# A change to a kernel

A Trainium2 kernel in raw Bass. Each change is traced through the code before it is run; then its result is given, and at the end why.

## The inputs

From the reference program:

~~~python
D_MODEL = 1024
BATCH = 1
SEQ = 1024
DEPTH = 2
DEC_BATCH = 8
DEC_SEQ = 4
PAST_LEN = 512
PAGE_SIZE = 128
HEAD_DIM = 128
N_MIXERS = 2
DIL_GROUPS = ((128, 1), (512, 4), (2048, 16))
N_GROUPS = len(DIL_GROUPS)
HEADS_PER_GROUP = 4
N_HEADS_A = N_GROUPS * HEADS_PER_GROUP
WIDTH_A_QKV = N_HEADS_A * HEAD_DIM
WIDTH_A_OUT = HEADS_PER_GROUP * HEAD_DIM
N_MEM = 256
MEM_HEADS = 4
WIDTH_MEM = MEM_HEADS * HEAD_DIM
N_HEADS_B = 8
WIDTH_B = N_HEADS_B * HEAD_DIM
CONV_W = 4
CHUNK = 64
BRANCH_A = WIDTH_A_OUT + WIDTH_MEM
BRANCH_B = WIDTH_B + WIDTH_MEM
IN_A = 3 * WIDTH_A_QKV + WIDTH_MEM + BRANCH_A
IN_B = 3 * WIDTH_B + 2 * N_HEADS_B + WIDTH_MEM + BRANCH_B
N_LAYERS_A = (DEPTH + 1) // 2
N_LAYERS_B = DEPTH // 2
N_BUCKETS = 32
MAX_EXACT = N_BUCKETS // 2
MAX_DIST = 2048
EPS = 1e-6
NEG = -1e30
SCALE = HEAD_DIM ** -0.5
kernel_name = 'dilated_swa_gated_delta_hybrid_step'
_drawn_inputs = setup_inputs
def setup_inputs(seed: int = 0) -> dict:
    key = jax.random.key(seed)
    ks = iter(jax.random.split(key, 32))
    def nrm(shape, scale):
        return jax.random.normal(next(ks), shape, jnp.float32) * scale
    def win(g):
        return (N_LAYERS_A, DEC_BATCH, min(DIL_GROUPS[g][0], PAST_LEN), HEADS_PER_GROUP, HEAD_DIM)
    mem_shape = (DEPTH, DEC_BATCH, N_MEM, MEM_HEADS, HEAD_DIM)
    dt = jnp.exp(jax.random.uniform(next(ks), (N_LAYERS_B, N_HEADS_B), jnp.float32,
                                    math.log(1e-3), math.log(1e-1)))
    return {
        'x_prompt': nrm((BATCH, SEQ, D_MODEL), 1.0),
        'x_sample': nrm((DEC_BATCH, DEC_SEQ, D_MODEL), 1.0),
        'cache_win_k0': nrm(win(0), 1.0),
        'cache_win_v0': nrm(win(0), 1.0),
        'cache_win_k1': nrm(win(1), 1.0),
        'cache_win_v1': nrm(win(1), 1.0),
        'cache_win_k2': nrm(win(2), 1.0),
        'cache_win_v2': nrm(win(2), 1.0),
        'state_conv': nrm((N_LAYERS_B, DEC_BATCH, CONV_W - 1, 3 * WIDTH_B), 1.0),
        'state_delta': nrm((N_LAYERS_B, DEC_BATCH, N_HEADS_B, HEAD_DIM, HEAD_DIM), 0.1),
        'cache_mem_k': nrm(mem_shape, 1.0),
        'cache_mem_v': nrm(mem_shape, 1.0),
        'mem_prompt': nrm((BATCH, N_MEM, D_MODEL), 1.0),
        'norm_w': 1.0 + nrm((DEPTH, D_MODEL), 0.02),
        'final_norm_w': 1.0 + nrm((D_MODEL,), 0.02),
        'rel_bias': nrm((N_BUCKETS, N_HEADS_A), 0.5),
        'w_in_a': nrm((N_LAYERS_A, D_MODEL, IN_A), D_MODEL ** -0.5),
        'w_out_a': nrm((N_LAYERS_A, BRANCH_A, D_MODEL), BRANCH_A ** -0.5),
        'w_in_b': nrm((N_LAYERS_B, D_MODEL, IN_B), D_MODEL ** -0.5),
        'conv_w': nrm((N_LAYERS_B, CONV_W, 3 * WIDTH_B), CONV_W ** -0.5),
        'a_log': jnp.log(jax.random.uniform(next(ks), (N_LAYERS_B, N_HEADS_B), jnp.float32, 1.0, 16.0)),
        'dt_bias': jnp.log(jnp.expm1(dt)),
        'o_norm_w': 1.0 + nrm((N_LAYERS_B, HEAD_DIM), 0.02),
        'w_out_b': nrm((N_LAYERS_B, BRANCH_B, D_MODEL), BRANCH_B ** -0.5),
        'w_mem_kv': nrm((DEPTH, D_MODEL, 2 * WIDTH_MEM), D_MODEL ** -0.5),
    }
def setup_inputs(seed=0):
    import zlib
    import numpy as np
    out = dict(_drawn_inputs(seed))
    spreads = {}
    factors = {}
    for name, (base, spread) in spreads.items():
        noise = np.random.default_rng([zlib.crc32(name.encode()), seed]).standard_normal(out[name].shape)
        drawn = base * np.exp(spread * noise) if base else spread * noise
        out[name] = jnp.asarray(drawn.astype(out[name].dtype))
    for name, factor in factors.items():
        out[name] = (out[name] * factor).astype(out[name].dtype)
    return out
~~~

## The kernel

This version passes the check below. Parts that the changes do not touch are left out, as marked.

~~~python
import math
from contextlib import ExitStack
import numpy as np
import concourse.bass as bass
from concourse import mybir
from concourse.alu_op_type import AluOpType as ALU
F32 = mybir.dt.float32
ACT = mybir.ActivationFunctionType
AX = mybir.AxisListType.X
P = 128
D = 1024
KD = D // P
SEQ = 1024
NT = SEQ // P
NB, DT = 8, 4
NS = NB * DT
TOK = SEQ + NS
E = 128
H = 4
GROUPS = ((128, 1), (512, 4), (2048, 16))
PAST = 512
QKV_A = 3 * H * E
HB = 8
# ... lines 24 to 31 left out
PART = TOK // 3
TAIL = SEQ - 2 * PART
RING = 4
# ... lines 35 to 48 left out
    for g, (win, dil) in enumerate(GROUPS):
# ... lines 50 to 85 left out
def after(eng, sem, value):
    if not isinstance(value, int) or value > 0:
        eng.wait_ge(sem, value)
# ... lines 89 to 95 left out
class Ring:
    def __init__(self, nc, tile, block_of):
        self.slots, self.block_of, self.begun = tile, block_of, 0
        self.loaded = [nc.alloc_semaphore(f"weights_loaded{i}") for i in range(RING)]
        self.used = nc.alloc_semaphore("weights_used")
    def load(self, sp, end):
        for b in range(self.begun, end):
            after(sp, self.used, b - RING + 1)
            sp.dma_start(self.slots[:, b % RING, :, :],
                         self.block_of(b).rearrange("(k p) c -> p k c", p=P)).then_inc(self.loaded[b % RING], 16)
        self.begun = max(self.begun, end)
    def wait(self, pe, b):
        pe.wait_ge(self.loaded[b % RING], 16 * (b // RING + 1))
def build(nc, ins, outs):
# ... lines 110 to 115 left out
    x1 = dram("x1", [TOK, D])
# ... lines 117 to 119 left out
    part = dram("part", [2, SEQ, OW])
    size = 52900
    sb = nc.alloc_sbuf_tensor("arena", [P, size], F32)
    at = [0]
    def take(*shape, rows=P):
        n = int(np.prod(shape))
        v = sb[0:rows, at[0]:at[0] + n]
        at[0] += n
        assert at[0] <= size, at
        if len(shape) == 2:
            v = v.rearrange("p (a b) -> p a b", b=shape[1])
        elif len(shape) == 3:
            v = v.rearrange("p (a b c) -> p a b c", b=shape[1], c=shape[2])
        return v
# ... lines 134 to 136 left out
    hT_at = at[0]
    hT = take(KD, TOK)
    brT = take(12, TOK)
# ... lines 140 to 144 left out
    B2 = B1 + 3 * HB
# ... lines 146 to 150 left out
            c = 3 * QKV_A + (0, H * E, 2 * H * E)[i] + h * E
        return w_in_a[0][:, c:c + P]
    def gate_cols(s, i):
# ... lines 154 to 162 stand in the diff
            return w_mem[0][:, b * P:(b + 1) * P]
        if b < BM:
            return block_cols((b - B0) // 3, (b - B0) % 3)
        if b < B1:
            return w_mem[1][:, (b - BM) * P:(b - BM + 1) * P]
        if b < B2:
            c = (b - B1) % 3 * WB + (b - B1) // 3 * P
            return w_in_b[0][:, c:c + P]
        return gate_cols(*M_BLOCKS[b - B2])
    ring = Ring(nc, take(RING, KD, P), weight_block)
    mkT_at = at[0]
    mkT = take(2 * H, NMEM)
    mv = take(4, H * E)
    qs_at = at[0]
    qs, ks, vs = take(3, P), take(3, P), take(3, P)
    qms = take(P)
    zs = take(12, NS)
# ... lines 180 to 183 left out
    rbase = at[0]
    bank = [nc.alloc_psum_tensor(f"bank{i}", [P, 512], F32) for i in range(8)]
# ... lines 186 to 195 left out
    def phase_over():
        nc.clear_and_free_semaphores(list(phase_sems))
        phase_sems.clear()
        nc.all_engine_barrier()
    at[0] = rbase
    qkv = take(2, 3, TOK)
# ... lines 202 to 215 left out
    wo_a = sb[:, rbase:rbase + 8 * D].rearrange("p (k c) -> p k c", c=D)
# ... lines 217 to 219 left out
    def copy_cache(pool, src, dst, n, drop):
        for b in range(0, NB, 2):
            pool.dma_start(dst[0, b:b + 2, 0:n - drop].rearrange("b t h e -> b (t h e)"),
                           src[0, b:b + 2, drop:n].rearrange("b t h e -> b (t h e)")).then_inc(copies, 16)
# ... lines 224 to 239 left out
    at[0] = rbase
# ... lines 241 to 256 left out
    def mem_rows_out(sp, l):
        for dst, src in ((p_mk, mk_tok), (p_mv, mv)):
            sp.dma_start(dst[l, 0].rearrange("(c p) h e -> p c (h e)", p=P),
                         src[:, 2 * l:2 * l + 2, :]).then_inc(mem_out, 16)
# ... lines 261 to 265 left out
    def tables_in(pool):
# ... lines 267 to 269 left out
        for h in range(H):
            pool.dma_start(bias_s[h * NS:(h + 1) * NS].rearrange("p g c -> p (g c)"),
                           sampb[h].unsqueeze(0).to_broadcast([NB, DT, 6 * P])).then_inc(tab_in, 16)
# ... lines 273 to 280 left out
    with nc.Block() as block:
        @block.sync
        def _(sp):
# ... lines 284 to 291 left out
            sp.dma_start(wb, norm_w[0].unsqueeze(0).to_broadcast([P, D])).then_inc(w_in, 16)
# ... lines 293 to 313 left out
        def _(pe):
            def turn(b):
                pe.wait_ge(mem_ev, b + 1)
                after(pe, mem_tev, b)
                src = mkT[:, b, :] if b < 4 else vT_m[:, b % 2]
# ... lines 319 to 366 left out
        def _(act):
            def rooted(n):
# ... lines 369 to 372 left out
                nc.scalar.activation(stat[0:r, 16 + n:17 + n], stat[0:r, n:n + 1], ACT.Sqrt,
                                     scale=1.0 / D, bias=epsc[0:r]).then_inc(root, 1)
# ... lines 375 to 473 left out
    hT_words = sb[:, hT_at:hT_at + KD * TOK]
    ring_words = ring.slots.rearrange("p a b c -> p (a b c)")
# ... lines 476 to 497 left out
    q_of = [lambda g: qs[:, g, :], lambda g: qms]
    single = [[SETS[a][0][tiles[a][m[0]][1]][2] is not None for m in in_set[a]] for a in range(2)]
    Z_at = rbase + 10240
    Z_small = [sb[:, Z_at + i * NB * P:Z_at + (i + 1) * NB * P].rearrange("p (n c) -> p n c", c=P) for i in range(2)]
    Z_mem = sb[:, Z_at + 2 * NB * P:Z_at + 4 * NB * P].rearrange("p (n c) -> p n c", c=P)
    upper = brT[:, 8:12, :].rearrange("p a b -> p (a b)")
    Z_wide = upper[:, 0:NS * P].rearrange("p (n c) -> p n c", c=P)
    Z = [[Z_small[0], Z_wide, Z_small[1]], [Z_mem[:, 0:NB, :], Z_mem[:, NB:2 * NB, :]]]
    def spread(a, g):
        v = Z[a][g]
        own_cols = [[P + 1, NS], [NS, H]] if single[a][g] else [[P + DT, NB], [NS, H], [1, DT]]
        return bass.AP(v.tensor, v.offset, [v.ap[0]] + own_cols)
    def gathered(a, g, x):
        x = x.rearrange("p (h b t) -> p b h t", h=H, t=DT)
        return x if not single[a][g] else bass.AP(x.tensor, x.offset, [x.ap[0], [1, NS], [NS, H]])
    ENT = (14, 14, 16, 12)
    EBASE = (0, 14, 28, 44, 56)
    def permuted(v, g, u):
        if g != 1:
            return v[:, u * P:(u + 1) * P]
        o = 512 * (u // 4) + u % 4
        return v[:, o:o + 4 * P - 3:4]
    wide = lambda g, u: g == 3 or (g == 0 and u > 0) or (g == 1 and u >= 4)
    kprev = lambda g, u: u - 1 if g == 0 else u - 4
    m1_ev, m1_tr, m1_tev = (sem(f"mem1_{n}") for n in ("read", "turned", "turned_read"))
    (pj_done, pj_read, sc_done, sc_read, mx_done, p_done, p_norm, t_done, t_read, pv_done, o_read,
     og_out, og_in, comb_w, comb_e, comb_o) = (sem(n) for n in (
         "piece_done", "piece_read", "scores_done", "scores_read", "max_done", "probs_done", "probs_normed",
# ... lines 526 to 538 left out
    with nc.Block() as block:
        @block.sync
        def _(sp):
            ring.load(sp, B0 + 6)
            for s in range(NSTAGE):
                h, g = s // 4, s % 4
                e0 = EBASE[g] + 56 * h
                if g < 3:
                    sp.wait_ge(t_read, e0 + (6, 6, 8)[g])
                    for src, dst in ((ktok, (pk0, pk1, pk2)[g]), (vtok, (pv0, pv1, pv2)[g])):
                        d = dst[0, 0, :, h, :]
                        if g == 0:
                            sp.dma_start(d, src[:, NT - 1, :]).then_inc(kv_out, 16)
                        elif g == 1:
                            sp.dma_start(d.rearrange("(i r) e -> i r e", r=4), src[:, 4:8, :]).then_inc(kv_out, 16)
                        else:
                            for r in range(2):
                                sp.dma_start(d.rearrange("(i a r) e -> r i a e", a=8, r=2)[r],
                                             src[64 * r:64 * r + 64, :, :]).then_inc(kv_out, 16)
                if s + 2 < NSTAGE:
                    ring.load(sp, B0 + 3 * (s + 3))
                elif s + 2 == NSTAGE:
                    ring.load(sp, BM + RING)
# ... lines 562 to 580 left out
            for b in range(RING):
                for n in range(4 * b, 4 * b + 4):
                    sp.dma_start(home(n), cache_source(n)).then_inc(ldp[n], 16)
                ring.load(sp, BM + RING + b + 1)
# ... lines 585 to 587 left out
        def _(pe):
            def piece(s, j, ks=range(KD)):
# ... lines 590 to 595 left out
                for k in ks:
                    m = nc.tensor.matmul(bank[part_][:, 0:PART], ring.slots[:, (B0 + b) % RING, k, :],
# ... lines 598 to 604 left out
            def mem_block(b):
                ring.wait(pe, BM + b)
                after(pe, m1_ev, b - 1)
                for k in range(KD):
                    m = nc.tensor.matmul(bank[b % 2][:, 0:NMEM], ring.slots[:, (BM + b) % RING, k, :], memT[:, k, :, :],
                                         start=k == 0, stop=k == KD - 1)
                m.then_inc(ring.used, 1)
            def mem_turn(b):
                pe.wait_ge(m1_ev, b + 1)
                after(pe, m1_tev, b)
                src = mkT[:, H + b, :] if b < 4 else vT_m[:, b % 2]
                for c in range(2):
                    m = nc.tensor.transpose(bank[2][:, c * P:(c + 1) * P], src[:, c * P:(c + 1) * P], ident)
                m.then_inc(m1_tr, 1)
            def turn(e, pairs):
                after(pe, t_read, e - 1)
                for c, src in pairs:
                    m = nc.tensor.transpose(tB[e % 2][:, c * P:(c + 1) * P], src, ident)
                m.then_inc(t_done, 1)
            def scores(s, u):
                g, x = s % 4, unit(s, u)
                q = permuted(qkv[:, s % 2, 0], g if g < 3 else 0, u)
                after(pe, sc_read, x - 1)
                if g == 3:
                    k, c = mkT[:, s // 4, :], 0
                elif wide(g, u):
                    c = 0
                    o = (u - 1) * P if g == 0 else u % 4
                    k = qkv[:, s % 2, 1, o:o + 256] if g == 0 else qkv[:, s % 2, 1, o:o + 1021:4]
                else:
                    c, k = P, permuted(qkv[:, s % 2, 1], g, u)
                nc.tensor.matmul(sB[x % 2][:, c:256], q, k, start=True, stop=True).then_inc(sc_done, 1)
            def turn_probs(s, u):
                g, x, h = s % 4, unit(s, u), s // 4
                e = EBASE[g] + 56 * h + ENT[g] - (8 if g < 3 else 12) + u
# ... lines 640 to 643 left out
                cs = (0, 1) if wide(g, u) else (1,)
                turn(e, [(c, pr[:, x % 2, c * P:(c + 1) * P]) for c in cs])
            def values(s, u):
                g, x, h = s % 4, unit(s, u), s // 4
                e = EBASE[g] + 56 * h + ENT[g] - (8 if g < 3 else 12) + u
                cs = (0, 1) if wide(g, u) else (1,)
                pe.wait_ge(t_read, e + 1)
                after(pe, o_read, x)
                for c in cs:
                    w = pT[:, x % 2, c * P:(c + 1) * P]
                    if g == 3:
                        m = nc.tensor.matmul(oB[:, 0:P], mv[:, c, h * E:(h + 1) * E], w,
                                             start=c == cs[0], stop=c == 1)
                    else:
                        m = nc.tensor.matmul(oB[:, 0:P], w, vtok[:, kprev(g, u) if c == 0 else u, :],
                                             start=c == cs[0], stop=c == 1)
# ... lines 660 to 663 left out
            for s in range(NSTAGE):
                h, g = s // 4, s % 4
                pe.wait_ge(pj_read, 9 * (s + 1))
                if g < 3:
                    e = EBASE[g] + 56 * h
                    for t in range(4):
                        beside(s, PARTS[max(t - 2, 0):max(t - 1, 0)])
                        turn(e + t, [(c, permuted(qkv[:, s % 2, 2], g, 2 * t + c)) for c in range(2)])
                    for t, us in enumerate(((6, 7), (4, 5)) if g == 0 else ((4, 5), (6, 7)) if g == 1 else
                                           ((0, 1), (2, 3), (4, 5), (6, 7))):
                        beside(s, PARTS[t + 2:t + 3])
                        turn(e + 4 + t, [(c, permuted(qkv[:, s % 2, 1], g, us[c])) for c in range(2)])
# ... lines 676 to 697 left out
        def _(act):
            def piece(s, j):
# ... lines 700 to 706 left out
                if part_ < 2:
                    act.wait_ge(pj_done, 2 * b + part_ + 1)
                else:
                    act.wait_ge(ring.used, B0 + b + 1)
                n = PART if part_ < 2 else TAIL
                src, dst = bank[part_][:, 0:n], qkv[:, s % 2, i, part_ * PART:part_ * PART + n]
                if g == 2:
                    src = src.rearrange("e (i r) -> e i r", r=16)
                    dst = qkv[:, s % 2, i, 0:SEQ].rearrange("e (r i) -> e i r", r=16)[:, part_ * PART // 16:
                                                                                         (part_ * PART + n) // 16]
                m = nc.scalar.activation(dst, src, f)
                if part_ == 2:
                    if g < 3:
                        dst = (qs, ks, vs)[i][:, g, h * NS:(h + 1) * NS]
                    else:
                        dst = (qms[:, h * NS:(h + 1) * NS], zs[:, h, :], zs[:, H + h, :])[i]
                    m = nc.scalar.activation(dst, bank[2][:, TAIL:PART], f)
# ... lines 724 to 759 left out
        def _(dve):
# ... lines 761 to 824 left out
            for s in range(NSTAGE):
# ... lines 826 to 859 left out
                if g == 3:
                    for t in range(4):
                        e = EBASE[3] + 56 * h + 8 + t
                        dve.wait_ge(t_done, e + 1)
                        nc.vector.tensor_tensor(brT[:, h, t * 256:(t + 1) * 256], tB[e % 2][:, 0:256],
                                                qkv[:, s % 2, 1, t * 256:(t + 1) * 256], ALU.mult).then_inc(t_read, 1)
# ... lines 866 to 892 left out
    at[0] = rbase + 8 * D
    xs = take(2, D)
    assert at[0] == Z_at
    at[0] = Z_at + 4 * NB * P
# ... lines 897 to 913 left out
        _, g, ts = SETS[a][0][c]
# ... lines 915 to 945 left out
    with nc.Block() as block:
        @block.sync
        def _(sp):
            def load(n):
                x, last, _ = home_of[n]
                if last is not None:
                    pa, pi, pkv = loads[last]
                    if pkv == 0:
                        sp.wait_ge(ktd, turns[("key", pa, pi)] + 1)
                    else:
                        sp.wait_ge(vd, nth[(pa, pi)] + 1)
                elif x >= 7:
                    sp.wait_ge(ktd, turns[("key", *order[NPRE - 1])] + 1)
                sp.dma_start(home(n), cache_source(n)).then_inc(ldc[x], 16)
# ... lines 960 to 975 left out
        def _(pool):
# ... lines 977 to 985 left out
            pool.dma_start(wb, norm_w[1].unsqueeze(0).to_broadcast([P, D])).then_inc(w_in, 16)
# ... lines 987 to 993 left out
            for src, dsts in ((kn, (sk0, sk1, sk2)), (vn, (sv0, sv1, sv2))):
                for g in range(3):
                    m = dsts[g].shape[2]
                    for h in range(H):
                        pool.dma_start(dsts[g][0, :, m - DT:m, h, :], src[g][h * NS:(h + 1) * NS, :]).then_inc(outd, 16)
# ... lines 999 to 1156 left out
        def _(act):
            def squared(n):
# ... lines 1159 to 1164 left out
                nc.scalar.activation(stat[0:r, 16 + n:17 + n], stat[0:r, n:n + 1], ACT.Sqrt,
                                     scale=1.0 / D, bias=epsc[0:r]).then_inc(root, 1)
# ... lines 1167 to 1202 left out
        def _(dve):
# ... lines 1204 to 1251 left out
            def probs_spread(a):
                for part_ in range(2 - a):
# ... lines 1254 to 1257 left out
                    for k in range(n):
                        src = b[:, k * P:(k + 1) * P]
                        x = 4 * part_ + k
                        if a:
                            nc.vector.tensor_copy(spread(1, x), gathered(1, x, src)).then_inc(ptv, 1)
                        elif x % 2:
                            if x == 1:
                                dve.wait_ge(outd, 16 * 6 * H)
                            nc.vector.tensor_copy(pn[x // 2], src).then_inc(ptv, 1)
                        else:
                            nc.vector.tensor_copy(spread(0, x // 2), gathered(0, x // 2, src)).then_inc(ptv, 1)
# ... lines 1269 to 1276 left out
            def sample_out(a):
                w = turns[("sum", a, 0)]
                dve.wait_ge(ktd, w + 1)
                nc.vector.tensor_tensor(brT[:, H * a:H * a + H, SEQ:TOK],
                                        bank[BK0 + w % 2][:, 0:P].rearrange("p (h t) -> p h t", h=H),
                                        zs[:, H * a:H * a + H, :], ALU.mult).then_inc(ob, 1)
# ... lines 1283 to 1329 left out
    phase_over()
    at[0] = rbase
    xpad = take(3, SEQ + CW - 1)
    xpad_s = take(3, NB * (CW - 1 + DT))
    qkvT = take(2, 3, SEQ)
    AT_at = at[0]
    AT, MT = (take(NT, P) for _ in range(2))
    LT = take(4, P)
    small_at = at[0]
    take(4, P)
    MTd, Md = (sb[:, small_at + o:small_at + o + P].rearrange("p (c e) -> p c e", e=32) for o in (0, P + 16))
# ... lines 1341 to 1347 left out
    conv_t = take(NS).rearrange("p (b t) -> p b t", t=DT)
    o_sb = take(NT, P)
    t1, r_sb, vn = take(2, P), take(2, P), take(2, P)
    S = take(2, P)
    cst = take(24, NB * (CW - 1))
# ... lines 1353 to 1356 left out
    hd = take(2, 8, NT)
    MQ, ZM = (rbase + 16100, rbase + TOK), (rbase + 16100 + TOK, rbase + 3 * TOK)
# ... lines 1359 to 1364 stand in the diff
    nconv = sb[:, qs_at:qs_at + 24 * 27].rearrange("p (b r) -> p b r", r=27)
    sd = flat(bias_s).rearrange("p (i t) -> p i t", i=3)
    gate_cols_of = ((0, 384), (384, 768), (768, TOK))
    temps = sb[:, AT_at:AT_at + 3 * 1024]
# ... lines 1369 to 1374 left out
    GR = ((0, 4), (4, 8))
    NPB = 9
    NWB = 5
    NG_ = 2 * HB
    RSLOT = {0: (0, "a"), 1: (0, "b"), 2: (0, "c"), 4: (1, "a"), 5: (1, "b"), 6: (1, "c"),
             8: (2, "a"), 9: (2, "b"), 10: (2, "c"), 12: (3, "a"), 13: (3, "b"), 14: (3, "c")}
    SLOTS = range(16)
# ... lines 1382 to 1392 left out
    def r_names(g, s):
        cl, x = RSLOT[s]
# ... lines 1395 to 1398 left out
    for G in range(NG_ + 1):
        for s in SLOTS:
            if G < NG_:
                work += [(G, n) for n in p_names(s)]
            if s == AT_SS and G + 1 < NG_:
# ... lines 1404 to 1406 left out
            if G and s in RSLOT:
                work += [(G - 1, n) for n in r_names(G - 1, s)]
    work.append((NG_ - 1, "ot"))
# ... lines 1410 to 1415 left out
    (pd, pr_, wk, rd_act, rd_dve, cvd, sild, sqd, hdv, hda, exd, mt0, onm, sqo, fac, tails, sqrt_o, cstep, xzero,
# ... lines 1417 to 1438 left out
    def both(k):
        w, t = 1 << k, P + 16 - (1 << k)
        v = sb[:, small_at + w:small_at + w + 2 * t].rearrange("p (t x) -> p t x", t=2)[:, :, 0:P]
        return v.rearrange("p t (r two w) -> p t r two w", two=2, w=w)[:, :, :, 0, :]
# ... lines 1443 to 1456 stand in the diff
    assert starts[-1] == len(units)
    def units_at(G, s, half=None):
        lo = starts[G] + sum(a + b for a, b in slots[G][:s])
        mid, hi = lo + slots[G][s][0], lo + sum(slots[G][s])
# ... lines 1461 to 1466 left out
    with nc.Block() as block:
        @block.sync
        def _(sp):
# ... lines 1470 to 1472 left out
            for b in range(3 * HB):
                if b % 3 == 2 and b // 3 >= 3:
                    state_away(b // 3 - 3)
                ring.load(sp, B1 + b + 1)
# ... lines 1477 to 1483 stand in the diff
        @block.tensor
        def _(pe):
            def unit(h, j, k):
# ... lines 1487 to 1493 left out
                m = nc.tensor.matmul(bank[j % 3][:, 0:PART], ring.slots[:, (B1 + b) % RING, k, :], part_in(k, part_),
# ... lines 1495 to 1583 left out
            def matrix_step(G, s):
                h, cs = G // 2, range(*GR[G % 2])
# ... lines 1586 to 1602 left out
                else:
# ... lines 1604 to 1615 left out
                    else:
# ... lines 1617 to 1625 left out
                        else:
                            to_tiles(G, f"zt{k}", [((0, P // 2), X_last[P // 2:P, n, :], MT[P // 2:P, c, P // 2:P])
                                                   for n, c in enumerate(cs)])
# ... lines 1629 to 1642 left out
            for G in range(NG_ + 1):
                for s in SLOTS:
                    if G < NG_:
                        matrix_step(G, s)
                    if s == AT_SS and G + 1 < NG_:
# ... lines 1648 to 1652 left out
                    if G and s in RSLOT:
# ... lines 1654 to 1656 left out
            outputs(NG_ - 1)
        @block.scalar
        def _(act):
            def gate_piece(j):
                i, part_ = j // 3, j % 3
                if part_ < 2:
# ... lines 1663 to 1673 stand in the diff
                    return gate_piece(j)
                i, part_ = PIECES[j]
                if part_ == 0 and h:
                    act.wait_ge(cvd, 3 * (2 * h - 1) + i + 1)
                    act.wait_ge(tails, 3 * (h - 1) + i + 1)
                if part_ < 2:
# ... lines 1680 to 1682 left out
                    nc.scalar.copy(xpad[:, i, 3 + part_ * PART:3 + (part_ + 1) * PART],
                                   bank[EARLY + j if early else j % 3][:, 0:PART]).then_inc(pr_, 1)
                else:
                    act.wait_ge(ring.used, B1 + 3 * h + i + 1)
                    nc.scalar.copy(xpad[:, i, 3 + 2 * PART:3 + SEQ], bank[j % 3][:, 0:TAIL])
                    nc.scalar.copy(xpad_s[:, i, :].rearrange("p (b w) -> p b w", w=7)[:, :, 3:7],
                                   bank[j % 3][:, TAIL:PART].rearrange("p (b t) -> p b t", t=DT)).then_inc(pr_, 1)
            def silu(g, i):
                h, gr = g // 2, g % 2
                if gr:
                    act.wait_ge(cvs, 3 * h + i + 1)
                    nc.scalar.activation(sd[:, i, h * NS:(h + 1) * NS], sd[:, i, h * NS:(h + 1) * NS], ACT.Silu)
                act.wait_ge(cvd, 3 * g + i + 1)
# ... lines 1696 to 1715 left out
            def chunk_step(g, s):
                h, w = g // 2, hd[:, g // 2 % 2]
                cl, x = RSLOT[s]
# ... lines 1719 to 1787 left out
        def _(dve):
            own = Chain(nc, dve, "b_dve")
            stepped = [0]
            def conv(g, i, w):
# ... lines 1792 to 1797 left out
                src = xpad[:, i, gr * 512 + w:gr * 512 + w + 512]
# ... lines 1799 to 1803 left out
                if w == CW - 1:
                    x.then_inc(cvd, 1)
# ... lines 1806 to 1811 left out
            def norm_inverses(g):
                h, cs = group(g)
# ... lines 1814 to 1816 left out
            def factors(g):
                h, cs = group(g)
# ... lines 1819 to 1830 left out
            def out_factors(g):
                h, cs = group(g)
# ... lines 1833 to 1840 left out
            def matrix_step(G, s):
                h, cs = group(G)
# ... lines 1843 to 2003 left out
        def _(pool):
# ... lines 2005 to 2008 left out
            def samples(h, i):
# ... lines 2010 to 2013 left out
                nc.gpsimd.tensor_copy(nconv[:, b, 0:3], xpad[:, i, SEQ:SEQ + 3])
# ... lines 2015 to 2026 left out
                nc.gpsimd.tensor_copy(junk_p, onw).then_inc(tails, 1)
            def squares(g):
                cs = slice(GR[g % 2][0] * P, GR[g % 2][1] * P)
                if g:
                    left(pool, g - 1, "ss")
                for i, dst in enumerate((qsq, ksq)):
                    pool.wait_ge(sild, 3 * g + i + 1)
                    x = qkvT[:, g // 2 % 2, i, cs].rearrange("p (c t) -> p c t", t=P)
                    nc.gpsimd.tensor_tensor(dst, x, x, ALU.mult).then_inc(sqd, 1)
            def scale_outputs(g):
                cs = slice(*GR[g % 2])
                pool.wait_ge(fac, g + 1)
                nc.gpsimd.tensor_tensor(o_sb[:, cs, :], o_sb[:, cs, :],
                                        hd[:, g // 2 % 2, SO, cs].unsqueeze(2).to_broadcast([P, 4, P]),
                                        ALU.mult).then_inc(onm, 1)
            def spread_diagonals(G):
                readout(pool, G, f"zz{LEVELS - 3}")
                for src, dst, n in ((Md, M_half, 2), (MTd, MT[:, slice(*GR[G % 2]), :], 4)):
                    x = nc.gpsimd.tensor_tensor(
                        dst.rearrange("p c (i e) -> p c i e", e=32), src.unsqueeze(2).to_broadcast([P, 4, n, 32]),
# ... lines 2047 to 2059 left out
            for G in range(NG_ + 1):
                more = G % 2 and G + 2 < NG_
# ... lines 2062 to 2068 left out
                if G + 2 < NG_:
                    squares(G + 2)
                if G < NG_:
                    spread_diagonals(G)
# ... lines 2073 to 2086 stand in the diff
        "piece_done", "piece_read", "scores", "scores_read", "max", "exp", "normed", "turned", "turned_read",
        "values", "values_read", "gated", "conv_turned", "conv_read"))
    nco = stored["conv"]
    NP2 = 3 * len(M_BLOCKS)
    FIRST_M, LAST_M = IN_B + 3, 2
# ... lines 2092 to 2109 stand in the diff
            sp.wait_ge(or2, 8 * (H - 1))
            w_load(range(9, 11))
            ring.load(sp, B2 + 16)
        @block.tensor
        def _(pe):
            def piece(j):
                b, part_ = j // 3, j % 3
                if part_ == 0:
                    ring.wait(pe, B2 + b)
                after(pe, pr2d, j - IN_B - 2)
                for k in range(KD):
                    m = nc.tensor.matmul(bank[part_][:, 0:PART], ring.slots[:, (B2 + b) % RING, k, :],
# ... lines 2122 to 2138 left out
            for t in range(6):
                if t % 2 == 0:
                    piece(IN_B + t // 2)
# ... lines 2142 to 2146 left out
            for s in range(H):
                after(pe, pr2d, queries_read(s))
                for u in range(8):
                    x = 8 * s + u
                    after(pe, scr2, x - 1)
                    nc.tensor.matmul(bank[3 + x % 2][:, 0:256], mq_of(s)[:, u * P:(u + 1) * P], mkT[:, H + s, :],
# ... lines 2153 to 2166 left out
        def _(act):
            def piece(j):
                b, part_ = j // 3, j % 3
                s, i = M_BLOCKS[b]
                if part_ < 2:
                    act.wait_ge(p2, 2 * (b - IN_B // 3) + part_ + 1)
                else:
                    act.wait_ge(ring.used, B2 + b + 1)
                n = PART if part_ < 2 else TAIL
                cs = slice(part_ * PART, part_ * PART + n)
                if i == 0:
                    if part_ == 0:
                        after(act, or2, 8 * (s - 1))
                    dst, dst_s = mq_of(s)[:, cs], qms[:, s * NS:(s + 1) * NS]
                elif i == 1:
                    dst, dst_s = zm_of(s)[:, cs], zs[:, HB + s, :]
# ... lines 2183 to 2189 stand in the diff
                    m = nc.scalar.activation(dst_s, bank[2][:, TAIL:PART], f)
                m.then_inc(pr2d, 1)
            for j in range(IN_B, FIRST_M):
# ... lines 2193 to 2205 left out
        def _(dve):
# ... lines 2207 to 2221 left out
            def outputs(s, u):
                x = 8 * s + u
                dve.wait_ge(pv2, x + 1)
                nc.vector.tensor_tensor(brT[:, HB + s, u * P:(u + 1) * P], bank[7][:, 0:P],
                                        zm_of(s)[:, u * P:(u + 1) * P], ALU.mult).then_inc(or2, 1)
            for s in range(H):
                after(dve, pr2d, queries_read(s))
# ... lines 2229 to 2243 left out
        @block.gpsimd
        def _(pool):
            copy_cache(pool, ck0, sk0, 128, DT)
# ... lines 2247 to 2256 stand in the diff
    at[0] = rbase + TOK
    snew = take(2, 4, P)
# ... lines 2259 to 2266 stand in the diff
    sq = take(2, 256)
    kdec_s, vb_s = take(2, P), take(2, P)
    assert at[0] <= qs_at
    at[0] = ZM[0] + TOK
    MTs = take(2, P)
    sw, sm_ = take(2, 10), take(4)
    at[0] = hT_at
    xs, wb, junk = take(2, D), take(D), take(D)
    Zm = [take(NB, P), take(NB, P)]
    LTs, ATs, Ms, Xs, rs, vns, os_, t1s, KSr = (take(2, P) for _ in range(9))
    assert at[0] <= hT_at + KD * TOK
    kc = ring_words[:, 0:NC * 512].rearrange("p (n c) -> p n c", c=512)
# ... lines 2279 to 2286 stand in the diff
    steps += [("key", i) for i in range(3, 8)] + [("m", 0)] + [("key", i) for i in range(8, 11)] + [("x", 0)]
    steps += [("key", i) for i in range(11, 14)] + [("z", 0)] + [("key", i) for i in range(14, 16)]
# ... lines 2289 to 2299 left out
    rows = lambda o: NS if tile_of[o] == NT else P
# ... lines 2301 to 2309 left out
    (zz, zd, qz, qd, ktd, std, ssr, smx, sexp, sn, ptv, vd, oc, ob) = (
# ... lines 2311 to 2319 left out
    def spread(v):
        return bass.AP(v.tensor, v.offset, [v.ap[0]] + [[P + DT, NB], [NS, H], [1, DT]])
# ... lines 2322 to 2324 left out
        return range(2 * t, 2 * t + 2) if t >= 2 else ()
    FIRST_UNITS = 4
# ... lines 2327 to 2333 stand in the diff
                kv, i = n // NK, n % NK
                b, c = i % NB, i // NB
# ... lines 2336 to 2342 left out
            def state_load(n):
                q = n % NQ
                t, b = q // NB, q % NB
# ... lines 2346 to 2350 left out
            def state_store(m):
                t, b = m // NB, m % NB
# ... lines 2353 to 2375 left out
        def _(pool):
# ... lines 2377 to 2385 left out
            pool.dma_start(wb, final_w.unsqueeze(0).to_broadcast([P, D])).then_inc(w_in, 16)
            x_load(0)
            x_load(1)
            for v in Zm:
                nc.gpsimd.memset(v, 0.0).then_inc(zz, 1)
# ... lines 2391 to 2397 stand in the diff
            for o in range(NT + 1):
                store(o)
# ... lines 2400 to 2404 left out
        def _(pe):
# ... lines 2406 to 2409 left out
            def scores(i):
                w = turns[("key", i)]
                g = i // NB
                pe.wait_ge(krd[w % 2], w // 2 + 1)
                if i % NB == 0:
                    pe.wait_ge(qz, g + 1)
                for h in range(H):
                    x = nc.tensor.matmul(bank[BS][h * NS:(h + 1) * NS, g * P:(g + 1) * P],
                                         Zm[g][:, i % NB, h * NS:(h + 1) * NS], kT[:, w % 2, h * P:(h + 1) * P],
                                         start=i % NB == 0, stop=i % NB == NB - 1)
# ... lines 2420 to 2426 left out
            def value(i):
# ... lines 2428 to 2431 left out
                for h in range(H):
                    x = nc.tensor.matmul(bank[BS][h * NS:(h + 1) * NS, 0:P], Zm[i // NB][:, i % NB, h * NS:(h + 1) * NS],
                                         kc[:, j % NC, h * P:(h + 1) * P], start=i == 0, stop=i == NK - 1)
                x.then_inc(vd, 1)
            def state_products(j):
                t, b = j // NB, j % NB
# ... lines 2438 to 2441 left out
                for i in range(2):
                    for hh in range(H):
                        m = nc.tensor.matmul(bank[B7 - i][hh * NS:(hh + 1) * NS, t * P:(t + 1) * P],
                                             Zd[i][t][:, b, hh * NS:(hh + 1) * NS], stq[:, j % 3, hh, :],
                                             start=b == 0, stop=b == NB - 1)
# ... lines 2447 to 2585 left out
        def _(act):
            own = Chain(nc, act, "d_act_own")
            def squared(o):
# ... lines 2589 to 2592 left out
                nc.scalar.activation(stat[0:r, 16 + o:17 + o], stat[0:r, o:o + 1], ACT.Sqrt,
                                     scale=1.0 / D, bias=epsc[0:r]).then_inc(root, 1)
# ... lines 2595 to 2645 left out
        def _(dve):
# ... lines 2647 to 2684 left out
            for v in Zd_words:
                nc.vector.memset(v, 0.0).then_inc(zd, 1)
            for t in range(LAST):
# ... lines 2688 to 2765 left out
                elif s[0] == "sum":
# ... lines 2767 to 2770 left out
                    nc.vector.tensor_tensor(brT[:, HB:HB + H, SEQ:TOK],
                                            bank[BK0 + w % 2][:, 0:P].rearrange("p (h t) -> p h t", h=H),
                                            zs[:, HB:HB + H, :], ALU.mult).then_inc(ob, 1)
                elif s[0] == "dout":
                    dve.wait_ge(dpe, 9)
                    dst = brT[:, 0:HB, SEQ:TOK]
                    own(nc.vector.tensor_scalar(dst, bank[B5][:, 0:256].rearrange("p (h t) -> p h t", h=HB), onw, None,
                                                ALU.mult))
                    nc.vector.tensor_tensor(dst, dst, zs[:, 0:HB, :], ALU.mult).then_inc(ob, 1)
                for u in units_at(t):
# ... lines 2781 to 2786 left out
                        add(NT - 1, 0)
                        add(NT - 1, 1)
                    if u == SAMPLE_AT + 8:
# ... lines 2790 to 2795 stand in the diff
        def _(sp):
            sp.wait_ge(copies, 16 * NCOPY)
# ... lines 2798 to 2801 left out
def out_shapes():
    pw = [(1, 1, min(w, SEQ), H, E) for w, _ in GROUPS for _ in range(2)]
    sw = [(1, NB, min(w, PAST + DT), H, E) for w, _ in GROUPS for _ in range(2)]
    return ([(1, SEQ, D), (NB, DT, D)] + pw
            + [(1, 1, CW - 1, 3 * WB), (1, 1, HB, E, E), (2, 1, NMEM, H, E), (2, 1, NMEM, H, E)]
            + sw + [(1, NB, CW - 1, 3 * WB), (1, NB, HB, E, E)])
# ... lines 2808 to 2820 left out
~~~

## The check

Each version is built for the chip and then run in the instruction-level simulator with its race detector on. The run must end, and the outputs must be finite and agree with the reference within bounds. A version can fail by a data race, a semaphore race, a deadlock, NaN or inf, wrong values, a read of memory that it has not written, or a refusal by the build. The simulator fills memory that was never written with NaN and refuses most reads of bytes that still belong to an earlier tile.

## Change 1, to the kernel above

~~~diff
--- before.py
+++ after.py
@@ -154,9 +154,8 @@
         c = 3 * WB + 2 * HB
         c += (s * P, H * E + (HB + s) * P, H * E + 2 * s * P, H * E + (2 * s + 1) * P)[i]
         return w_in_b[0][:, c:c + P]
-    M_BLOCKS = [(0, 0), (0, 1)]
-    for s in range(H):
-        M_BLOCKS += [(s + 1, 0), (s + 1, 1)] * (s + 1 < H) + [(s, 2), (s, 3)]
+    M_BLOCKS = [(0, 0), (0, 1), (0, 2), (0, 3), (1, 0), (1, 1), (1, 2), (2, 0), (2, 1), (1, 3), (3, 0), (3, 1),
+                (2, 2), (2, 3), (3, 2), (3, 3)]
     M_AT = {x: n for n, x in enumerate(M_BLOCKS)}
     def weight_block(b):
         if b < B0:
@@ -1359,6 +1358,8 @@
     assert at[0] <= MQ[0]
     mq_of = lambda s: sb[:, MQ[s % 2]:MQ[s % 2] + TOK]
     zm_of = lambda s: sb[:, ZM[s % 2]:ZM[s % 2] + TOK]
+    ZO = ((rbase, rbase + 2 * TOK), (rbase + 6 * TOK, rbase + 7 * TOK))
+    zo_of = lambda s, i: sb[:, ZO[s % 2][i]:ZO[s % 2][i] + TOK]
     kdec = mkT[:, 0:H, :].rearrange("p a b -> p (a b)").rearrange("p (c e) -> p c e", e=P)
     vb = mv[:, 0:2, :].rearrange("p a b -> p (a b)").rearrange("p (c e) -> p c e", e=P)
     flat = lambda v: v.rearrange("p a b -> p (a b)")
@@ -1443,14 +1444,14 @@
     def side(v, k, b):
         return v.rearrange("p (r two w) -> p r two w", two=2, w=1 << k)[:, :, b, :]
     PER_HEAD = NPB * KD
-    IN_B = 6
+    IN_B = 12
     units = [(h, j, k) for h in range(HB) for j in range(NPB) for k in range(KD)]
     units += [(HB, j, k) for j in range(IN_B) for k in range(KD)]
     AHEAD = 24
     NORM_AT = 64
-    slots = [[(1, 2)] * 4 + [(1, 1)] * 12] * (NG_ - 3) + [[(1, 2)] * 4 + [(0, 0)] * 12]
-    slots += [[(0, int(s in RSLOT)) for s in SLOTS]] * 2
-    slots += [[(int(s in RSLOT and RSLOT[s][1] == "a"), int(s in RSLOT)) for s in SLOTS[:15]] + [(0, 8)]]
+    slots = [[(1, 2)] * 4 + [(1, 1)] * 12] * (NG_ - 3) + [[(1, 2)] * 4 + [(0, 1)] * 8 + [(0, 0)] * 4]
+    slots += [[(0, 1)] * 16, [(0, 2)] * 4 + [(0, 1)] * 12]
+    slots += [[(int(s in RSLOT), 2 * int(s in RSLOT)) for s in SLOTS[:15]] + [(4, 12)]]
     starts = [PER_HEAD + AHEAD]
     for w in slots:
         starts.append(starts[-1] + sum(a + b for a, b in w))
@@ -1477,7 +1478,9 @@
             state_away(HB - 3)
             ring.load(sp, B2 + RING)
             state_away(HB - 2)
+            ring.load(sp, B2 + RING + 3)
             state_away(HB - 1)
+            ring.load(sp, B2 + RING + 4)
             sp.wait_ge(s_out, 16 * HB)
             sp.wait_ge(stored["x1"], 16 * (NT + 1))
             sp.wait_ge(stored["new_rows"], 16 * 6 * H)
@@ -1663,11 +1666,16 @@
                     act.wait_ge(pd, 6 * HB + 2 * i + part_ + 1 - NEARLY)
                 else:
                     act.wait_ge(ring.used, B2 + i + 1)
+                if i == 2 and part_ == 0:
+                    act.wait_ge(cvd, 3 * NG_)
+                    act.wait_ge(tails, 3 * HB)
                 n = PART if part_ < 2 else TAIL
                 f = ACT.Silu if i else ACT.Copy
-                m = nc.scalar.activation((mq_of, zm_of)[i](0)[:, part_ * PART:part_ * PART + n], bank[j % 3][:, 0:n], f)
+                dst = zo_of(0, i - 2) if i > 1 else zm_of(0) if i else mq_of(0)
+                m = nc.scalar.activation(dst[:, part_ * PART:part_ * PART + n], bank[j % 3][:, 0:n], f)
                 if part_ == 2:
-                    m = nc.scalar.activation(zs[:, HB, :] if i else qms[:, 0:NS], bank[j % 3][:, TAIL:PART], f)
+                    dst_s = zs[:, i - 2, :] if i > 1 else zs[:, HB, :] if i else qms[:, 0:NS]
+                    m = nc.scalar.activation(dst_s, bank[j % 3][:, TAIL:PART], f)
                 m.then_inc(pr_, 1)
             def piece(h, j):
                 if h == HB:
@@ -2073,14 +2081,13 @@
             scale_outputs(NG_ - 1)
     phase_over()
     at[0] = rbase
-    take(4, TOK)
-    zo = take(2, 2, TOK)
+    take(8, TOK)
     sS2, pr2, pT2 = take(2, 256), take(2, 256), take(2, 256)
     conv_rows = take(24, P)[0:27]
     st2 = take(24)
     assert at[0] <= rbase + 13200
     offset = lambda n: rbase + n
-    WO_B = [offset(13200), offset(13200 + D), offset(0), offset(2 * TOK), mkT_at, mkT_at + 2048,
+    WO_B = [offset(13200), offset(13200 + D), offset(4 * TOK), offset(5 * TOK), mkT_at, mkT_at + 2048,
             offset(9984), offset(9984 + D), offset(9984 + 2 * D), MQ[0], ZM[0], mkT_at + 1024]
     wo_b = lambda k: sb[:, WO_B[k]:WO_B[k] + D]
     (p2, pr2d, sc2, scr2, mx2, ex2, nm2, tn2, tr2, pv2, or2, zo2, nct, ncr) = (sem(f"m_{n}") for n in (
@@ -2092,18 +2099,19 @@
     beside = lambda x: range(FIRST_M + x * (NP2 - FIRST_M - LAST_M) // (8 * H),
                              FIRST_M + (x + 1) * (NP2 - FIRST_M - LAST_M) // (8 * H))
     queries_read = lambda s: 3 * (M_AT[(s, 1)] + 1) - IN_B
-    with nc.Block() as block:
+    both_stages = ExitStack()
+    block = both_stages.enter_context(nc.Block())
+    if True:
         @block.sync
         def _(sp):
             def w_load(ks):
                 for k in ks:
                     sp.dma_start(wo_b(k), w_out_b[0][k * P:(k + 1) * P]).then_inc(w_out_in[1], 16)
             w_load(range(6))
-            ring.load(sp, B2 + 6)
             sp.wait_ge(ncr, 6)
             sp.dma_start(p_conv[0, 0].rearrange("w (b p) -> w b p", p=P), conv_rows[0:3]).then_inc(nco, 16)
             sp.dma_start(s_conv[0].rearrange("b w (k p) -> (b w) k p", p=P), conv_rows[3:27]).then_inc(nco, 16)
-            ring.load(sp, B2 + 10)
+            ring.load(sp, B2 + 11)
             sp.wait_ge(nco, 32)
             w_load(range(6, 9))
             ring.load(sp, B2 + 15)
@@ -2183,7 +2191,7 @@
                 else:
                     if part_ == 0:
                         after(act, zo2, 2 * (s - 2) + i - 1)
-                    dst, dst_s = zo[:, s % 2, i - 2, cs], zs[:, 2 * s + i - 2, :]
+                    dst, dst_s = zo_of(s, i - 2)[:, cs], zs[:, 2 * s + i - 2, :]
                 f = ACT.Silu if i else ACT.Copy
                 m = nc.scalar.activation(dst, bank[part_][:, 0:n], f)
                 if part_ == 2:
@@ -2247,10 +2255,9 @@
             copy_cache(pool, cv0, sv0, 128, DT)
             for s in range(H):
                 for i in range(2):
-                    pool.wait_ge(pr2d, 3 * (M_AT[(s, 2 + i)] + 1) - IN_B)
+                    after(pool, pr2d, 3 * (M_AT[(s, 2 + i)] + 1) - IN_B)
                     v = brT[:, 2 * s + i, 0:SEQ]
-                    nc.gpsimd.tensor_tensor(v, v, zo[:, s % 2, i, 0:SEQ], ALU.mult).then_inc(zo2, 1)
-    phase_over()
+                    nc.gpsimd.tensor_tensor(v, v, zo_of(s, i)[:, 0:SEQ], ALU.mult).then_inc(zo2, 1)
     def x1_of(n):
         return x1[n * P:min((n + 1) * P, TOK)]
     NB2, NC = 12, 7
@@ -2259,8 +2266,8 @@
     assert at[0] <= rbase + 2 * TOK
     at[0] = rbase + 3 * TOK
     vex = take(2, 4, P)
-    at[0] = rbase + 4 * TOK
-    Zd_words = [take(16 * P) for _ in range(2)]
+    at[0] = rbase + 6 * TOK
+    Zd_words = [sb[:, o:o + NB * P] for o in (rbase, rbase + 2 * TOK)] + [take(NB * P), take(NB * P)]
     stq = take(3, 4, P)
     assert at[0] <= WO_B[6]
     at[0] = mkT_at + 3 * 1024
@@ -2279,8 +2286,7 @@
     osum = ring_words[:, NC * 512:NC * 512 + P]
     S_m = ring_words[:, NC * 512 + P:NC * 512 + 3 * P].rearrange("p (n c) -> p n c", c=P)
     kT = sb[:, qs_at:qs_at + 1024].rearrange("p (n c) -> p n c", c=512)
-    Zd = [[Zd_words[i][:, t * NB * P:(t + 1) * NB * P].rearrange("p (n c) -> p n c", c=P) for t in range(2)]
-          for i in range(2)]
+    Zd = [[Zd_words[2 * i + t].rearrange("p (n c) -> p n c", c=P) for t in range(2)] for i in range(2)]
     NQ = 2 * NB
     NK = 2 * NB
     steps = [("ss", 0), ("kv", 0), ("kk", 0)] + [("key", i) for i in range(3)] + [("rows", 0)]
@@ -2327,7 +2333,7 @@
     LAST = NUNIT // 2
     rows2 = lambda b, o: b[:, o:o + 256].rearrange("p (t i) -> p t i", t=2)
     tl = lambda v, t: v[:, t * P:(t + 1) * P]
-    with nc.Block() as block:
+    if True:
         @block.sync
         def _(sp):
             def key_load(n):
@@ -2391,7 +2397,7 @@
             pool.wait_ge(zz, 2)
             for g in range(2):
                 nc.gpsimd.tensor_copy(spread(Zm[g]), gathered(qms)).then_inc(qz, 1)
-            pool.wait_ge(zd, 2)
+            pool.wait_ge(zd, 4)
             for i in range(2):
                 for t in range(2):
                     nc.gpsimd.tensor_copy(spread(Zd[i][t]), gathered(tl(sd[:, 1 - i, :], t))).then_inc(qd, 1)
@@ -2790,6 +2796,7 @@
                         normed(NT - 1)
             add(NT, 1)
             normed(NT)
+    both_stages.close()
     phase_over()
     with nc.Block() as block:
         @block.sync
~~~

### Trace

1. The hunks, in order.
- `M_BLOCKS`: new order of the 16 gate blocks. It moves `M_AT`, `gate_cols`, the ring blocks B2 to B2+15 and the `pr2d` counts.
- `ZO`/`zo_of`: the z buffers become four windows at rbase, +2·TOK, +6·TOK and +7·TOK.
- `IN_B` 6 to 12 and new `slots`: four blocks are now projected in the delta phase.
- Sync of the delta phase: two further `ring.load` calls.
- `gate_piece`: i runs to 3, with waits on `cvd` and `tails`.
- Mixer layout: `take(8, TOK)`; `WO_B[2]`, `WO_B[3]` go to 4·TOK and 5·TOK.
- Mixer block: held by an `ExitStack`; ring loads renumbered.
- Activation and gpsimd: `zo_of`, and `after` for a count that can be negative.
- The `phase_over()` between mixer and last stage goes; the last stage's `with nc.Block()` becomes `if True`.
- `Zd_words`: four pieces of NB·P, two at rbase and rbase+2·TOK, two from rbase+6·TOK; `stq` follows them. `zd` wait 2 to 4.
- `both_stages.close()` before the next `phase_over()`.

2. Units. Total: 8·9·8 + 12·8 = 672. `starts[0]` = 72+24 = 96. The slots sum to 13·36 = 468, then 12+8 = 20, 16, 8+12 = 20, and 12·3+16 = 52. That is 576 over 13+1+2+1 = 17 entries, and 96+576 = 672. `assert starts[-1] == len(units)` holds.

3. Ring loads in the delta phase. Block b waits for `used` of b−3. `B2+RING+3` loads up to B2+6, needing `used` = B2+3, so block B2+2 consumed; `B2+RING+4` loads B2+7, needing B2+3 consumed. Can this block itself? Blocks B2 to B2+3 are already requested by `ring.load(sp, B2 + RING)` and are consumed as pieces 0 to 11 without anything from the later loads. It closes. In the mixer, loads to B2+11, +15 and +16 continue from B2+8, with the same gating.

4. z written early. `zo_of(0,0)` is words 0 to 1055 from rbase, `zo_of(0,1)` 2112 to 3167. These cover parts of `xpad` (3·1027 = 3081 words) and the start of `xpad_s`. `act.wait_ge(cvd, 3 * NG_)` = 48 waits for every conv and `tails` = 24 for every sample step on gpsimd. The printed `xpad` writer is the activation engine itself, with copies that those convs read. Whether `tails` follows every sample-row read rests partly on left-out lines; the printed increment follows the `nconv` copy. No fault is shown here.

5. Mixer counts. (0,2) gives 3·3−12 = −3 and (0,3) gives 0. `after` skips both, and these pieces were finished before the previous `phase_over`. (3,3) gives 48−12 = 36, all 36 mixer pieces. The four z windows do not meet MQ[1] (+TOK), ZM[1] (+3·TOK) or the weights at 4·TOK to 4·TOK+1024 and 5·TOK to 5·TOK+1024. `sS2` begins at 8·TOK, after 7·TOK+TOK. These bounds close.

6. Could the reordered blocks lock? (2,0) is index 7, so its first piece is 21. FIRST_M = 15 and the span is 31, so `beside(7)` is 15+217//32 = 21 up to 22. There the activation engine waits for `or2` ≥ 8, the output of unit 7. If its exp of unit 7 comes earlier in its queue, this resolves; PE can go on to piece 23, which needs only `pr2d` = 9 (piece 20). The activation loop's order is left out, so this is left open, as possible only. (3,0), piece 30, falls in `beside(16)` and waits for `or2` ≥ 16, with unit 15 already past.

7. The removed barrier. `phase_over()` held `nc.all_engine_barrier()`, which ordered every mixer access by the compute engines before any last-stage access. Now each engine runs from its mixer code into its last-stage code alone. The Trainium skill states that the engines have their own instruction streams and synchronize only through semaphores. Which memory is reused, and by whom?

8. `Zd_words`. VectorE runs `for v in Zd_words: nc.vector.memset(v, 0.0)` before its main loop. Piece 0 is rbase to rbase+1023, inside `zo_of(2,0)`; piece 1 is rbase+2112 to +3135, inside `zo_of(2,1)`. Pieces 2 and 3 are 6336 to 7359 and 7360 to 8383, inside `zo_of(3,0)` = 6336 to 7391 and `zo_of(3,1)` = 7392 to 8447 (piece 2 and the first 32 words of piece 3 lie in the former).
- Readers: gpsimd `tensor_tensor(v, v, zo_of(s, i)[:, 0:SEQ], ALU.mult).then_inc(zo2, 1)`. For s=2 it waits for `pr2d` 39−12 = 27 and 42−12 = 30; for s=3, 33 and 36.
- Writers of s=3: activation pieces 42 to 47. LAST_M = 2 keeps pieces 46 and 47 until after the 32 units.
Does VectorE reach its memset only after these? Its last mixer instruction is `outputs(3, 7)`, which waits for `pv2` = 32. That follows the score and value chain, not pieces 46 and 47, nor `zo2`. `or2` orders gpsimd or activation behind VectorE in places, but not VectorE behind `zo2`. No printed VectorE line waits for `zo2` or `pr2d` = 36: its largest is `queries_read(3)` = 3·12−12 = 24.
So memset and multiply touch the same bytes with nothing printed to order them. The lines ahead of the memset are left out, and the diff alters none of them.

9. The same for `kc` over the ring. `kc` is 7·512 = 3584 words, all of slots 0 to 2 and half of slot 3. The mixer's sync queue ends with `or2` ≥ 24 and `ring.load(sp, B2 + 16)`, whose last wait is `used` = B2+12. PE still has B2+12 to B2+15 to read. A following `key_load` writes over those slots; any wait for `used` = B2+16 would have to stand in the left-out lines, where the former barrier made it unnecessary.

10. Further: `stq` starts at rbase+6336+2048 = 8384, and 3·512 words reach 9920. It covers the last 64 words of `zo_of(3,1)`, of which columns 992 to 1023 are read by the gpsimd multiply, and `sS2`, `pr2`, `pT2` from 8448. Its loads are on the sync queue, which has no printed wait for `or2` = 32 or `zo2` = 8.

11. The gpsimd side is sounder. Its last-stage `wb`, `x_load` and `Zm` writes over `hT` come after its own `pr2d` ≥ 36, so the matmuls reading `hT` are finished. `pool.wait_ge(zd, 4)` matches four memsets, and `qd` copies stay behind it. On `hT` that queue closes.

12. PE in the last stage reads `brT` rows 0 to 7, written by gpsimd with `zo2`, and rows 8 to 11. The printed change adds no wait there; the lines are left out.

13. Weighing. The unit count, ring order, z addresses and `zd` count hold. The `or2` lock is only possible. The lost barrier leaves the `Zd_words` memset against the `zo_of` accesses and the sync loads against ring reads without a printed order, and the diff adds no replacement wait. The forecast is a data race at the joint of the two stages, with the `or2` wait at piece 21 as the lesser alternative.

Verdict before the run: it fails with a data race (chance of passing: 15 in 100).

### Result

The version failed with a data race.

~~~text
RaceCondition: Single-core race (core 0)
WRITE(arena) without proper synchronization with prior op READ(arena) which is PE instruction #9594, but this WRITE is only synchronized with PE instructions through #9592. The current op is SDMA packets on HWDGE queue of SP (qSPDynamicHW) engines 0,1,2,3,4,5,6,7,8,9,10,11,12,13,14,15 (#344 on engine 0).
Prior Instruction I-20112 :  PE Matmult wait:S[m_piece_read]>=24 out=[dt.float32@bank2_set:[[512, 128], [1, 352]]] in=[dt.float32@arena_set+2496:[[52900, 128], [1, 352]], dt.float32@arena_set+22912:[[52900, 128], [1, 128]]] start_tensor_calc=True stop_tensor_calc=False tile_size=(128, 128) tile_position=(0, 0) 
Current Instruction I-20925 :  SP DMACopy out=[dt.float32@arena_set+22912:[[52900, 128], [1, 512]]] in=[dt.float32@in_cache_mem_k_set+1048576:[[512, 128], [1, 512]]] queue=qSPDynamicHW mode=Copy oob_is_err=True cce_op=AluOpType.bypass single_packet=False ant_dge_precooked=True  update:S[wb_cache_loaded0]+=16
~~~

## Trying a fix

Step 9 found it. Arena +22912 is ring slot 0: PE #9594 opens piece 38 (38−12−2 = 24) of block B2+12, and SP #344 is a `cache_mem_k` load into `kc`. Steps 8 and 10 name more reuse, so every engine needs the mixer's final counts.

~~~diff
--- before.py
+++ after.py
@@ -2100,4 +2100,7 @@
                              FIRST_M + (x + 1) * (NP2 - FIRST_M - LAST_M) // (8 * H))
     queries_read = lambda s: 3 * (M_AT[(s, 1)] + 1) - IN_B
+    def mixer_over(eng):
+        for done, count in ((ring.used, B2 + len(M_BLOCKS)), (pr2d, NP2 - IN_B), (or2, 8 * H), (zo2, 2 * H)):
+            eng.wait_ge(done, count)
     both_stages = ExitStack()
     block = both_stages.enter_context(nc.Block())
@@ -2250,4 +2253,5 @@
                 turned(s, 7)
                 outputs(s, 7)
+            mixer_over(dve)
         @block.gpsimd
         def _(pool):
@@ -2259,4 +2263,5 @@
                     v = brT[:, 2 * s + i, 0:SEQ]
                     nc.gpsimd.tensor_tensor(v, v, zo_of(s, i)[:, 0:SEQ], ALU.mult).then_inc(zo2, 1)
+            mixer_over(pool)
     def x1_of(n):
         return x1[n * P:min((n + 1) * P, TOK)]
@@ -2337,4 +2342,5 @@
         @block.sync
         def _(sp):
+            mixer_over(sp)
             def key_load(n):
                 kv, i = n // NK, n % NK
@@ -2414,4 +2420,5 @@
                 after(pe, krd[w % 2], w // 2)
                 return bank[BK0 + w % 2]
+            mixer_over(pe)
             def scores(i):
                 w = turns[("key", i)]
@@ -2592,4 +2599,5 @@
         def _(act):
             own = Chain(nc, act, "d_act_own")
+            mixer_over(act)
             def squared(o):
                 r = rows(o)
~~~

The four final counts are B2+16, 36, 32 and 8. All come from mixer code that needs nothing of the last stage, so no cycle arises. They order the ring, `Zd_words`, `stq`, `brT` and PSUM reuse, each engine waiting on its own count too. Remaining risks are a left-out instruction after a final increment, one ahead of the PE wait, or a semaphore that relied on the removed clearing. A pass is likelier than not. Chance of passing: 77 in 100.

The patched version passed the check.

The run confirms that the joint is ordered for the checker; the patched version was not run on a chip. The patch cures the fault but adds more order than needed: all five engines wait for all four counts, which gives up nearly all overlap across the joint. "Every engine needs" them is too strong, and SP raises none of the four. The place of the PE wait rests partly on left-out lines; no hunk was tested alone.

## Why change 1 failed

The deciding rule, from the code and the Trainium skill's overview: engines synchronize only through semaphores. Before the change, `phase_over()` with its `nc.all_engine_barrier()` ordered every compute engine's mixer reads before the last stage's loads. A chip may be harmed too, since piece 38 could multiply by cache rows in place of weights.

The trace in hindsight. The forecast was right. Step 7 found the lost barrier, and step 9 decided it: `PE still has B2+12 to B2+15 to read` covers the reported pair. Step 13 listed the `Zd_words` memset before this pair. That race, and the `stq` loads of step 10, were not reported by the first run, which stopped at the ring; the patched version orders both behind the mixer's final counts. Step 9 left a later wait to unseen lines, and the message settles that none covered this read. The possible lock of step 6 did not arise: the reported matmul waits for a count that takes in pieces 12 to 35, so the activation engine had already passed pieces 21 and 30, and the patched version ran to its end. Steps 4, 6, 8 and 12 rested partly on left-out lines.

To carry over. When a barrier between two stages is removed, take each buffer the later stage lays over the earlier one's storage and check that waits, directly or through a chain, order the new writer after the last old read and the last old write, not just after the last refill of a ring. Check in the same way that each value the later stage takes from the earlier one is read only after its last write.
